# Second layer's modulation sums moved from the vector engine to the Pool engine inside the MLP loop, with loads and weight splits interleaved per unit

A Trainium2 kernel in raw Bass, reviewed for correctness before it was run.

## The reference

~~~python
import math
import jax, jax.numpy as jnp
from jax import lax
import numpy as np
D_MODEL = 1024
BATCH = 1
SEQ = 1024
DEPTH = 2
DEC_BATCH = 1
DEC_SEQ = 32
PAST_LEN = 256
CHUNK = 64
QBLOCK = 128
HEAD_DIM = 64
N_RET = 6
N_FOX = 6
N_DIFF = 6
DIFF_QK = HEAD_DIM // 2
RET_W = N_RET * HEAD_DIM
FOX_W = N_FOX * HEAD_DIM
DIFF_W = N_DIFF * HEAD_DIM
MIX_W = RET_W + FOX_W + DIFF_W
IN_W = 4 * RET_W + 3 * FOX_W + N_FOX + 3 * DIFF_W
D_FF = 4 * D_MODEL
ROPE_THETA = 10000.0
EPS = 1e-6
FORGET_BIAS = 3.0
kernel_name = 'hybrid_streaming_encoder_step'
def _split_points():
    sizes = [RET_W] * 4 + [FOX_W] * 3 + [N_FOX] + [DIFF_W] * 3
    return [int(s) for s in np.cumsum(sizes)[:-1]]
def _rmsnorm(x, g):
    xf = x.astype(jnp.float32)
    y = xf * lax.rsqrt(jnp.mean(xf * xf, axis=-1, keepdims=True) + EPS)
    return (y * g.astype(jnp.float32)).astype(x.dtype)
def _group_norm(x, g, b):
    B, L = x.shape[0], x.shape[1]
    xf = x.astype(jnp.float32)
    mu = jnp.mean(xf, axis=-1, keepdims=True)
    xc = xf - mu
    y = (xc * lax.rsqrt(jnp.mean(xc * xc, axis=-1, keepdims=True) + EPS)).reshape(B, L, -1)
    return (y * g.astype(jnp.float32) + b.astype(jnp.float32)).astype(x.dtype)
def _head_rmsnorm(x, g):
    B, L = x.shape[0], x.shape[1]
    xf = x.astype(jnp.float32)
    y = (xf * lax.rsqrt(jnp.mean(xf * xf, axis=-1, keepdims=True) + EPS)).reshape(B, L, -1)
    return (y * g.astype(jnp.float32)).astype(x.dtype)
def _rope(x, pos):
    half = x.shape[-1] // 2
    inv = ROPE_THETA ** (-jnp.arange(half, dtype=jnp.float32) / half)
    ang = pos.astype(jnp.float32)[:, None] * inv[None, :]
    shp = (1, x.shape[1]) + (1,) * (x.ndim - 3) + (half,)
    cos = jnp.cos(ang).reshape(shp)
    sin = jnp.sin(ang).reshape(shp)
    xf = x.astype(jnp.float32)
    x1, x2 = xf[..., :half], xf[..., half:]
    return jnp.concatenate([x1 * cos - x2 * sin, x1 * sin + x2 * cos], axis=-1).astype(x.dtype)
def _retention(q, k, v, s0):
    B, L, H, dk = q.shape
    C = min(CHUNK, L)
    n = L // C
    log_g = jnp.log1p(-jnp.exp2(-5.0 - jnp.arange(H, dtype=jnp.float32)))
    qc = q.astype(jnp.float32).reshape(B, n, C, H, dk)
    kc = k.astype(jnp.float32).reshape(B, n, C, H, dk) * (dk ** -0.5)
    vc = v.astype(jnp.float32).reshape(B, n, C, H, -1)
    idx = jnp.arange(C, dtype=jnp.float32)
    intra_decay = jnp.exp(log_g[:, None, None] * jnp.abs(idx[:, None] - idx[None, :]))
    scores = jnp.einsum('bnihd,bnjhd->bnhij', qc, kc) * intra_decay
    intra = jnp.einsum('bnhij,bnjhe->bnihe', scores, vc)
    k_w = jnp.exp((C - 1.0 - idx)[:, None] * log_g[None, :])
    u = jnp.einsum('bnjhd,bnjhe->nbhde', kc * k_w[:, :, None], vc)
    chunk_decay = jnp.exp(C * log_g)[:, None, None]
    def step(s, u_c):
        return chunk_decay * s + u_c, s
    s_last, s_before = lax.scan(step, s0.astype(jnp.float32), u)
    q_w = jnp.exp((idx + 1.0)[:, None] * log_g[None, :])
    cross = jnp.einsum('bnihd,nbhde->bnihe', qc * q_w[:, :, None], s_before)
    out = (intra + cross).reshape(B, L, H, -1)
    return out.astype(q.dtype), s_last
def _fox_attention(q, k, v, fq, fk, q_pos, k_pos):
    B, Lq, H, d = q.shape
    qb_len = min(QBLOCK, Lq)
    nb = Lq // qb_len
    scale = d ** -0.5
    q_blocks = q.reshape(B, nb, qb_len, H, d).transpose(1, 0, 2, 3, 4)
    f_blocks = fq.reshape(B, nb, qb_len, H).transpose(1, 0, 2, 3)
    p_blocks = q_pos.reshape(nb, qb_len)
    fk_t = jnp.transpose(fk, (0, 2, 1))[:, :, None, :]
    def block(args):
        qq, fqq, pq = args
        s = jnp.einsum('bqhd,bkhd->bhqk', qq, k, preferred_element_type=jnp.float32) * scale
        s = s + jnp.transpose(fqq, (0, 2, 1))[:, :, :, None] - fk_t
        mask = k_pos[None, :] <= pq[:, None]
        p = jax.nn.softmax(jnp.where(mask, s, -jnp.inf), axis=-1)
        return jnp.einsum('bhqk,bkhd->bqhd', p.astype(v.dtype), v)
    out = lax.map(block, (q_blocks, f_blocks, p_blocks))
    return out.transpose(1, 0, 2, 3, 4).reshape(B, Lq, H, d)
def _diff_attention(q, k, v, lam, q_pos, k_pos):
    B, Lq, H, _, dq = q.shape
    qb_len = min(QBLOCK, Lq)
    nb = Lq // qb_len
    scale = dq ** -0.5
    q_blocks = q.reshape(B, nb, qb_len, H, 2, dq).transpose(1, 0, 2, 3, 4, 5)
    p_blocks = q_pos.reshape(nb, qb_len)
    k_chunk = k_pos // CHUNK
    def block(args):
        qq, pq = args
        s = jnp.einsum('bqhcd,bkhcd->cbhqk', qq, k, preferred_element_type=jnp.float32) * scale
        mask = k_chunk[None, :] <= (pq // CHUNK)[:, None]
        p = jax.nn.softmax(jnp.where(mask, s, -jnp.inf), axis=-1)
        a = p[0] - lam * p[1]
        return jnp.einsum('bhqk,bkhd->bqhd', a.astype(v.dtype), v)
    out = lax.map(block, (q_blocks, p_blocks))
    return out.transpose(1, 0, 2, 3, 4).reshape(B, Lq, H, -1)
def _token_mixers(h, pos, k_pos, past, lam_init, w_in, b_forget, ret_norm_g, ret_norm_b,
                  lam_q1, lam_k1, lam_q2, lam_k2, diff_norm_g):
    B, L, _ = h.shape
    proj = h @ w_in
    rq, rk, rv, rg, fq, fk, fv, ff, dq, dk, dv = jnp.split(proj, _split_points(), axis=-1)
    rq = _rope(rq.reshape(B, L, N_RET, HEAD_DIM), pos)
    rk = _rope(rk.reshape(B, L, N_RET, HEAD_DIM), pos)
    rv = rv.reshape(B, L, N_RET, HEAD_DIM)
    fq = fq.reshape(B, L, N_FOX, HEAD_DIM)
    fk = fk.reshape(B, L, N_FOX, HEAD_DIM)
    fv = fv.reshape(B, L, N_FOX, HEAD_DIM)
    logf = jax.nn.log_sigmoid(ff.astype(jnp.float32) + b_forget.astype(jnp.float32))
    dq = _rope(dq.reshape(B, L, N_DIFF, 2, DIFF_QK), pos)
    dk = _rope(dk.reshape(B, L, N_DIFF, 2, DIFF_QK), pos).reshape(B, L, N_DIFF, HEAD_DIM)
    dv = dv.reshape(B, L, N_DIFF, HEAD_DIM)
    if past is None:
        s0 = jnp.zeros((B, N_RET, HEAD_DIM, HEAD_DIM), jnp.float32)
        fk_all, fv_all, logf_all, dk_all, dv_all = fk, fv, logf, dk, dv
    else:
        pfk, pfv, plogf, pdk, pdv, s0 = past
        fk_all = jnp.concatenate([pfk.astype(fk.dtype), fk], axis=1)
        fv_all = jnp.concatenate([pfv.astype(fv.dtype), fv], axis=1)
        logf_all = jnp.concatenate([plogf.astype(jnp.float32), logf], axis=1)
        dk_all = jnp.concatenate([pdk.astype(dk.dtype), dk], axis=1)
        dv_all = jnp.concatenate([pdv.astype(dv.dtype), dv], axis=1)
    r_out, s_new = _retention(rq, rk, rv, s0)
    r_out = jax.nn.silu(rg) * _group_norm(r_out, ret_norm_g, ret_norm_b)
    f_cum = jnp.cumsum(logf_all, axis=1)
    f_out = _fox_attention(fq, fk_all, fv_all, f_cum[:, -L:], f_cum, pos, k_pos)
    lq1, lk1 = lam_q1.astype(jnp.float32), lam_k1.astype(jnp.float32)
    lq2, lk2 = lam_q2.astype(jnp.float32), lam_k2.astype(jnp.float32)
    lam = jnp.exp(jnp.sum(lq1 * lk1)) - jnp.exp(jnp.sum(lq2 * lk2)) + lam_init
    d_out = _diff_attention(dq, dk_all.reshape(B, -1, N_DIFF, 2, DIFF_QK), dv_all, lam, pos, k_pos)
    d_out = _head_rmsnorm(d_out, diff_norm_g) * (1.0 - lam_init)
    mix = jnp.concatenate([r_out, f_out.reshape(B, L, FOX_W), d_out.astype(r_out.dtype)], axis=-1)
    return mix, (fk, fv, logf, dk, dv, s_new)
def _trunk_layer(x, c, pos, k_pos, past, lam_init, norm1_g, norm2_g, w_ada, b_ada, w_in, b_forget,
                 ret_norm_g, ret_norm_b, lam_q1, lam_k1, lam_q2, lam_k2, diff_norm_g, w_out, w_up, w_down):
    mod = jax.nn.silu(c) @ w_ada + b_ada
    sh1, sc1, g1, sh2, sc2, g2 = jnp.split(mod[:, None, :], 6, axis=-1)
    h = _rmsnorm(x, norm1_g) * (1.0 + sc1) + sh1
    mix, new_state = _token_mixers(h, pos, k_pos, past, lam_init, w_in, b_forget, ret_norm_g, ret_norm_b,
                                   lam_q1, lam_k1, lam_q2, lam_k2, diff_norm_g)
    x = x + g1 * (mix @ w_out)
    h = _rmsnorm(x, norm2_g) * (1.0 + sc2) + sh2
    x = x + g2 * (jnp.square(jax.nn.relu(h @ w_up)) @ w_down)
    return x, new_state
def setup_inputs(seed: int = 0) -> dict:
    key = jax.random.key(seed)
    ks = jax.random.split(key, 32)
    f32 = jnp.float32
    def nrm(k, shape, scale):
        return jax.random.normal(k, shape, f32) * scale
    return {
        'x_prompt': nrm(ks[0], (BATCH, SEQ, D_MODEL), 1.0),
        'x_sample': nrm(ks[1], (DEC_BATCH, DEC_SEQ, D_MODEL), 1.0),
        'cache_fox_k': nrm(ks[2], (DEPTH, DEC_BATCH, PAST_LEN, N_FOX, HEAD_DIM), 1.0),
        'cache_fox_v': nrm(ks[3], (DEPTH, DEC_BATCH, PAST_LEN, N_FOX, HEAD_DIM), 1.0),
        'cache_fox_logf': jax.nn.log_sigmoid(nrm(ks[4], (DEPTH, DEC_BATCH, PAST_LEN, N_FOX), 1.0) + FORGET_BIAS),
        'cache_diff_k': nrm(ks[5], (DEPTH, DEC_BATCH, PAST_LEN, N_DIFF, HEAD_DIM), 1.0),
        'cache_diff_v': nrm(ks[6], (DEPTH, DEC_BATCH, PAST_LEN, N_DIFF, HEAD_DIM), 1.0),
        'state_ret': nrm(ks[7], (DEPTH, DEC_BATCH, N_RET, HEAD_DIM, HEAD_DIM), 0.5),
        'c_prompt': nrm(ks[8], (BATCH, D_MODEL), 1.0),
        'c_sample': nrm(ks[9], (DEC_BATCH, D_MODEL), 1.0),
        'norm1_g': 1.0 + nrm(ks[10], (DEPTH, D_MODEL), 0.05),
        'norm2_g': 1.0 + nrm(ks[11], (DEPTH, D_MODEL), 0.05),
        'w_ada': nrm(ks[12], (DEPTH, D_MODEL, 6 * D_MODEL), D_MODEL ** -0.5),
        'b_ada': nrm(ks[13], (DEPTH, 6 * D_MODEL), 0.02),
        'w_in': nrm(ks[14], (DEPTH, D_MODEL, IN_W), D_MODEL ** -0.5),
        'b_forget': FORGET_BIAS + nrm(ks[15], (DEPTH, N_FOX), 0.1),
        'ret_norm_g': 1.0 + nrm(ks[16], (DEPTH, RET_W), 0.05),
        'ret_norm_b': nrm(ks[17], (DEPTH, RET_W), 0.02),
        'lam_q1': nrm(ks[18], (DEPTH, DIFF_QK), 0.1),
        'lam_k1': nrm(ks[19], (DEPTH, DIFF_QK), 0.1),
        'lam_q2': nrm(ks[20], (DEPTH, DIFF_QK), 0.1),
        'lam_k2': nrm(ks[21], (DEPTH, DIFF_QK), 0.1),
        'diff_norm_g': 1.0 + nrm(ks[22], (DEPTH, DIFF_W), 0.05),
        'w_out': nrm(ks[23], (DEPTH, MIX_W, D_MODEL), MIX_W ** -0.5),
        'w_up': nrm(ks[24], (DEPTH, D_MODEL, D_FF), D_MODEL ** -0.5),
        'w_down': nrm(ks[25], (DEPTH, D_FF, D_MODEL), D_FF ** -0.5),
        'final_g': 1.0 + nrm(ks[26], (D_MODEL,), 0.05),
    }
def reference(x_prompt, x_sample, cache_fox_k, cache_fox_v, cache_fox_logf, cache_diff_k, cache_diff_v,
              state_ret, c_prompt, c_sample, norm1_g, norm2_g, w_ada, b_ada, w_in, b_forget,
              ret_norm_g, ret_norm_b, lam_q1, lam_k1, lam_q2, lam_k2, diff_norm_g, w_out, w_up, w_down,
              final_g):
    lp = x_prompt.shape[1]
    ls = x_sample.shape[1]
    past_len = cache_fox_k.shape[2]
    p_pos = jnp.arange(lp, dtype=jnp.int32)
    s_pos = past_len + jnp.arange(ls, dtype=jnp.int32)
    s_kpos = jnp.arange(past_len + ls, dtype=jnp.int32)
    xp, xs = x_prompt, x_sample
    p_new, s_new = [], []
    for li in range(DEPTH):
        lam_init = 0.8 - 0.6 * math.exp(-0.3 * li)
        layer_w = (norm1_g[li], norm2_g[li], w_ada[li], b_ada[li], w_in[li], b_forget[li],
                   ret_norm_g[li], ret_norm_b[li], lam_q1[li], lam_k1[li], lam_q2[li], lam_k2[li],
                   diff_norm_g[li], w_out[li], w_up[li], w_down[li])
        xp, ps = _trunk_layer(xp, c_prompt, p_pos, p_pos, None, lam_init, *layer_w)
        past = (cache_fox_k[li], cache_fox_v[li], cache_fox_logf[li], cache_diff_k[li], cache_diff_v[li],
                state_ret[li])
        xs, ss = _trunk_layer(xs, c_sample, s_pos, s_kpos, past, lam_init, *layer_w)
        p_new.append(ps)
        s_new.append(ss)
    y_prompt = _rmsnorm(xp, final_g)
    y_sample = _rmsnorm(xs, final_g)
    p_fox_k = jnp.stack([s[0] for s in p_new])
    p_fox_v = jnp.stack([s[1] for s in p_new])
    p_fox_logf = jnp.stack([s[2] for s in p_new])
    p_diff_k = jnp.stack([s[3] for s in p_new])
    p_diff_v = jnp.stack([s[4] for s in p_new])
    p_ret_state = jnp.stack([s[5] for s in p_new])
    s_fox_k = jnp.stack([s[0] for s in s_new])
    s_fox_v = jnp.stack([s[1] for s in s_new])
    s_fox_logf = jnp.stack([s[2] for s in s_new])
    s_diff_k = jnp.stack([s[3] for s in s_new])
    s_diff_v = jnp.stack([s[4] for s in s_new])
    s_ret_state = jnp.stack([s[5] for s in s_new])
    return (y_prompt, y_sample, p_fox_k, p_fox_v, p_fox_logf, p_diff_k, p_diff_v, p_ret_state,
            s_fox_k, s_fox_v, s_fox_logf, s_diff_k, s_diff_v, s_ret_state)
_drawn_inputs = setup_inputs
def setup_inputs(seed=0):
    import zlib
    import numpy as np
    out = dict(_drawn_inputs(seed))
    spreads = {}
    factors = {'cache_fox_logf': 12.008,
     'ret_norm_g': 3.54,
     'ret_norm_b': 8.0,
     'lam_q1': 3.147,
     'lam_q2': 2.898,
     'lam_k2': 5.83,
     'diff_norm_g': 2.706}
    for name, (base, spread) in spreads.items():
        noise = np.random.default_rng([zlib.crc32(name.encode()), seed]).standard_normal(out[name].shape)
        drawn = base * np.exp(spread * noise) if base else spread * noise
        out[name] = __import__('jax').numpy.asarray(drawn.astype(out[name].dtype))
    for name, factor in factors.items():
        out[name] = (out[name] * factor).astype(out[name].dtype)
    return out
~~~

## The kernel before

This version passed the check below.

Parts that the change does not touch are left out, as marked.

~~~python
import numpy as np
import concourse.bass as bass
import concourse.mybir as mybir
D, FF, L = 1024, 4096, 2
TP, TS, PAST, CHUNK = 1024, 32, 256, 64
T = TP + TS
KB = D // 128
HD, PAIRS = 64, 3
GW = 352
GROUPS = T // GW
QT = 9
NKEY = T + PAST
UNIT = 1024
UNITS = [4, 3, 3]
OUT_UNITS = 4
MLP_CHUNKS, FB = 8, 4
PAIR_BASE = [0, 16, 29]
OUT_BASE = [12, 25, 38]
MLP_BASE = 42
NU = MLP_BASE + 8 * MLP_CHUNKS
ADA_CHUNKS, ADA_W, ADA_SLOTS = 8, 768, 4
EXP_AND_LN, LN_FINE = 6, 5
SQS = 6
EPS = 1e-6
NEG = -1e30
PHASES = 11
PRIME = 3
# ... lines 28 to 43 left out
PRODUCTS = key_products()
NP = len(PRODUCTS)
BLOCK_END = [i for i, p in enumerate(PRODUCTS) if p[8]]
COMPONENTS = [0, 2, 4]
ROW_STEPS = [0, 1, 2, 3, 4, "turn 0", 5, 6, 7, 8, "turn 1"]
STEPS = [[], ["gates 0", "gates 1", "gates 2"] + ROW_STEPS, ROW_STEPS]
GATE_COLUMNS = [(0, 512), (512, 512), (1024, NKEY - 1024)]
EARLY_AT = [[], [1, 2, 3, 5, 6, 7, 8], [5, 6, 7, 8]]
TURNED_TILES = [range(0, 4), range(4, 9)]
STEP_AT = [3, 4, 5, 6, 7, 8, 9, 10, 11, 12]
STORES = [0, 4, 4]
PROJ_BANK = [6, 0, 0]
MS_BANK = [6, 4, 7]
GATE_BANK = [6, 7, 3]
EARLY = [0, 1, 2]
Q_CHUNKS = [(0, 384), (384, 768), (768, T)]
K_CHUNKS = [(0, 384), (384, 768), (768, NKEY)]
# ... lines 61 to 79 left out
def build(nc, I, O):
    F32, F32R, BF = mybir.dt.float32, mybir.dt.float32r, mybir.dt.bfloat16
    ALU, ACT, AX = mybir.AluOpType, mybir.ActivationFunctionType, mybir.AxisListType
# ... lines 83 to 95 left out
    h_lo = sb("h_lo", [128, KB * T], F32R)
    w_hi = sb("w_hi", [128, 3, UNIT], F32R)
    w_lo = sb("w_lo", [128, 3, UNIT], F32R)
    raw = sb("raw", [128, 2, UNIT])
    ident = sb("ident", [128, 128])
    mean_of = sb("mean_of", [128, 128])
# ... lines 102 to 111 left out
    consts = sb("consts", [128, 4])
    cond = sb("cond", [128, KB, 2])
    cond_e = sb("cond_e", [128, KB, 2])
    mod_of = [sb(f"mod{li}", [128, 48, 2]) for li in range(L)]
# ... lines 116 to 139 left out
    sq_b, mlp_end = at("sq_b", [128, 2, GW], F32, e)
    ada_w, e = at("ada_w", [128, ADA_SLOTS, ADA_W], F32, mlp_end)
    ada_acc, _ = at("ada_acc", [128, 2, 2, ADA_W], F32, e)
    sq, e = at("sq", [128, SQS, GW], F32, region_b)
    tn, e = at("tn", [128, 2, GW], F32, e)
# ... lines 145 to 153 left out
    o_tok, e = at("o_tok", [128, QT, 128], F32, own)
    gate, e = at("gate", [128, T], F32, e)
    states, e = at("states", [128, 19, HD], F32, e)
    s_mix, e = at("s_mix", [128, 2, 128], F32, e)
    decay, e = at("decay", [128, 2, 128], F32, e)
    sq_r, _ = at("sq_r", [128, QT * 128], F32, e)
    stack_k, stack_q = [None, None], [None, None]
    e = own
    for z in range(2):
        stack_k[z], e = at(f"stack_k{z}", [128, NKEY], F32R, e)
        stack_q[z], e = at(f"stack_q{z}", [128, T], F32R, e)
    cum_bf, _ = at("cum_bf", [128, NKEY], BF, e)
    v_flat = v_tok[:].rearrange("p t y d -> p t (y d)")
    fz, e = at("fz", [6, T], F32, region_b)
    fe, e = at("fe", [6, T], F32, e)
    cum, e = at("cum", [6, NKEY], F32, e)
    cum_mid, e = at("cum_mid", [6, NKEY], BF, e)
    tri, e = at("tri", [128, 128 + 512], F32, e)
    lf_tok, e = at("lf_tok", [128, 11, 6], F32, e)
    wf_raw, e = at("wf_raw", [128, 176], F32, e)
    wf_hi, e = at("wf_hi", [128, 176], F32R, e)
    wf_lo, e = at("wf_lo", [128, 176], F32R, e)
    assert e <= own + 2 * 4 * (NKEY + T)
    ps = nc.alloc_psum_tensor("ps", [128, 8, 512], F32)
    psf = ps[:].rearrange("p b c -> p (b c)")
    def S(name):
        return nc.alloc_semaphore(name)
    passed, const_in, x_in, layer_in, act_self, dve_self, pool_hi = S("passed"), S("const_in"), S("x_in"), S("layer_in"), S("act_self"), S("dve_self"), S("pool_hi")
    act_done, dve_done = S("act_done"), S("dve_done")
    ada_in = [S(f"ada_in{i}") for i in range(ADA_SLOTS)]
    raw_in = [S("raw_in0"), S("raw_in1")]
    raw_used, w_ready, w_used = S("raw_used"), S("w_ready"), S("w_used")
    cond_exp, cond_ready = S("cond_exp"), S("cond_ready")
    ada_done, mod_ps, mod_kept, scaled_in = S("ada_done"), S("mod_ps"), S("mod_kept"), S("scaled_in")
    lam_dot, lam_exp = S("lam_dot"), S("lam_exp")
    sq_ready, sq_ready_dve, sq_used, rb_ready, tn_ready, hi_ready, lo_ready = [
        S(n) for n in ("sq_ready", "sq_ready_dve", "sq_used", "rb_ready", "tn_ready", "hi_ready", "lo_ready")]
    up_ps, up_relu, up_hi, up_lo, down_ps, down_kept, sq_kept = [
        S(n) for n in ("up_ps", "up_relu", "up_hi", "up_lo", "down_ps", "down_kept", "sq_kept")]
    out_ps, out_kept = S("out_ps"), S("out_kept")
    y_ready, y_out = S("y_ready"), S("y_out")
    f_ps, f_exp, f_ln, f_z, f_log, f_turned, f_tok, f_cum, f_rows, f_wsplit, f_in, f_cache, f_out = [
        S(n) for n in ("f_ps", "f_exp", "f_ln", "f_z", "f_log", "f_turned", "f_tok", "f_cum", "f_rows", "f_wsplit", "f_in",
                       "f_cache", "f_out")]
    M = []
    for m in range(3):
        names = ["proj", "qk_kept", "v_kept", "turned", "qkT_kept", "o_ps", "o_kept", "stat", "rstd", "normed",
                 "mix_turned", "mix_hi_kept", "mix_lo_kept", "kv_out", "cache_k", "cache_v"]
        names += [["u_ps", "state_kept", "s_ps", "s_kept", "gate_ps", "gate_exp", "gate_kept", "y_pre", "y_gated",
                   "decay_in", "state_in", "state_out"],
                  ["step", "step_used", "k_high", "q_high", "copies", "low", "parts", "st", "exped", "pv", "inverse",
                   "blocked", "framed"],
                  ["step", "step_used", "k_high", "q_high", "copies", "low", "parts", "st", "exped", "pv", "inverse",
                   "blocked", "framed", "at_zero", "fixed", "squared", "ms", "rstd_kept", "scaled"]][m]
        M.append({n: S(f"m{m}_{n}") for n in names})
    def head_of(m, a):
        return a if m == 1 else a // 2
    CONSTS = [(ident[:], "c_ident"), (mean_of[:], "c_mean"), (ident_bf[:], "c_ident_bf"), (mask_bf[:], "c_mask"),
              (sel[:], "c_sel"), (head_mean[:], "c_head_mean"), (rope_r[:], "c_rope_r"), (rope_d[:], "c_rope_d"), (kw_t[:], "c_kw"), (qw_t[:], "c_qw"),
              (cd_t[:], "c_cd"), (consts[:], "c_consts"), (final_g[:], "final_g"), (cond[:], "c")]
    LAYER = [[(ada_bias[:, li], "b_ada"), (norm_g[:, li], "norm_g"), (vec[:, li], "vec"), (bias_f[:, li:li + 1], "b_forget"),
              (lam_v[:, li], "lam"), (lam_c[:, li], "c_lam")] for li in range(L)]
    def settle(e):
        e.sem_inc(passed, 1)
    def from_layer(name, li):
        src = I[name][ds(li, 1)]
        dims = "abcdef"[:len(src.shape) - 1]
        return src.rearrange(f"o {' '.join(dims)} -> (o {dims[0]}) {' '.join(dims[1:])}")
    def pair_ap(a, n):
        src = a[ds(n, 1)]
        dims = "abcdef"[:len(src.shape) - 1]
        return src.rearrange(f"o {' '.join(dims)} -> (o {dims[0]}) {' '.join(dims[1:])}")
    def begin(e, li, p):
        e.wait_ge(act_done, li * PHASES + (p + PRIME))
        e.wait_ge(dve_done, li * PHASES + (p + PRIME))
    PASSES = [(w_hi, 0), (w_lo, 0), (w_hi, 1)]
    with nc.Block() as block:
        @block.sync
        def _(sp):
            def ada_load(li, f, u):
                g = (li * ADA_CHUNKS + f) * KB + u
                sp.wait_ge(ada_done, 2 * g + 2)
                sp.dma_start(ada_w[:, u % ADA_SLOTS, :], I["w_ada"][ds(g, 1)].rearrange(
                    "o p c -> (o p) c")).then_inc(ada_in[u % ADA_SLOTS], 16)
            def raw_load(u, s):
                sp.wait_ge(raw_used, u + (PRIME - 2))
                sp.dma_start(raw[:, s, :], I["w"][ds(u, 1)].rearrange("o p c -> (o p) c")).then_inc(raw_in[s], 16)
            for f in range(ADA_CHUNKS):
                for u in range(KB):
                    ada_load(0, f, u)
            for li in range(L):
                settle(sp)
                with sp.Fori(0, MLP_BASE // 2) as r:
                    for s in range(2):
                        raw_load(li * NU + r * 2 + s, s)
                settle(sp)
                with sp.Fori(0, MLP_CHUNKS) as f:
                    for u in range(8):
                        raw_load(f * 8 + (li * NU + MLP_BASE + u), u % 2)
                    if li + 1 < L:
                        sp.wait_ge(act_done, li * PHASES + (PRIME + 9))
                        sp.wait_ge(dve_done, li * PHASES + (PRIME + 9))
                        for u in range(KB):
                            ada_load(li + 1, f, u)
        @block.gpsimd
        def _(pool):
            pool.sem_inc(raw_used, PRIME - 1)
            def split(li, u, uc, slot, width, used):
                pool.wait_ge(raw_in[uc % 2], (li * (NU // 2) + (u - uc % 2) // 2 + 1 if isinstance(u, int) else u) * 16)
                pool.wait_ge(w_used, used)
                settle(pool)
                pool.tensor_copy(w_hi[:, slot, 0:width], raw[:, uc % 2, 0:width]).then_inc(pool_hi, 1)
                pool.wait_ge(pool_hi, 1)
                pool.sem_clear(pool_hi)
                pool.tensor_tensor(w_lo[:, slot, 0:width], raw[:, uc % 2, 0:width], w_hi[:, slot, 0:width].bitcast(F32),
                                   ALU.subtract).then_inc(w_ready, 1)
                pool.wait_ge(w_ready, li * NU + u + 1 if isinstance(u, int) else used_after[0])
                pool.sem_inc(raw_used, 1)
            def repeat(n, a):
                s = M[2]
                for c in range(3):
                    if c == 0:
                        pool.wait_ge(s["qkT_kept"], n * 9 + 9)
                        pool.wait_ge(s["cache_k"], (n + 1) * 16)
                        pool.wait_ge(s["st"], n * (4 * NP) + (a - 1) * NP)
                    row_k, row_q = {2: (32, 0), 3: (64, 32)}[a]
                    (k0, k1), (q0, q1) = K_CHUNKS[c], Q_CHUNKS[c]
                    settle(pool)
                    pool.tensor_copy(stack_k[a % 2][row_k:row_k + 32, k0:k1],
                                     kT[32 * a:32 * a + 32, k0:k1]).then_inc(pool_hi, 1)
                    pool.wait_ge(pool_hi, 1)
                    pool.sem_clear(pool_hi)
                    pool.tensor_copy(stack_q[a % 2][row_q:row_q + 32, q0:q1],
                                     qT[32 * a:32 * a + 32, q0:q1]).then_inc(s["copies"], 1)
                    pool.wait_ge(s["copies"], n * 12 + split_count(2, a, c))
            used_after = [None]
            for li in range(L):
                slots = []
                for m in range(3):
                    slots += [2, 0, 1, 1][:UNITS[m]] * PAIRS + [0, 1] * (OUT_UNITS // 2)
                for u, slot in enumerate(slots):
                    before = [v for v in range(u) if slots[v] == slot]
                    last = before[-1] + 1 if before else 0
                    split(li, u, u, slot, UNIT, li * NU + (last + 1))
                    if u >= PAIR_BASE[2] and u < OUT_BASE[2] and (u - PAIR_BASE[2]) % 3 == 2:
                        for a in (2, 3):
                            repeat(li * PAIRS + (u - PAIR_BASE[2]) // 3, a)
                settle(pool)
                with pool.Fori(0, 4 * MLP_CHUNKS) as r:
                    for s in range(2):
                        used_after[0] = li * NU + r * 2 + (MLP_BASE + s + 1)
                        split(li, li * (NU // 2) + r + (MLP_BASE // 2 + 1), s, s, UNIT,
                              li * NU + r * 2 + (MLP_BASE + s - 1 + 1))
        @block.tensor
        def _(pe):
            mm = nc.tensor.matmul
            turn = nc.tensor.transpose
            pe.sem_inc(w_used, 1)
            pe.sem_inc(sq_used, SQS)
            pe.wait_ge(const_in, 16 * len(CONSTS))
            pe.wait_ge(cond_ready, 1)
            def ada_sum(li, f, buf):
                g = li * ADA_CHUNKS + f
                pe.wait_ge(ada_done, g * (2 * KB) + (2 * KB + 2 * ADA_SLOTS))
                pe.wait_ge(mod_kept, g + 1)
                settle(pe)
                for b in range(ADA_W // 128):
                    for q in range(2):
                        last = mm(ps[:, 7, 2 * b + q:2 * b + q + 1], ada_acc[:, buf, q, b * 128:(b + 1) * 128], consts[:, 1:2],
                                  start=True, stop=True)
                last.then_inc(mod_ps, 1)
            def norm(li, c):
                for g in range(GROUPS):
                    for k in range(KB):
                        if g == 0 and k % 2:
                            pe.wait_ge(sq_ready_dve, c * 4 + (k // 2 + 1))
                        else:
                            pe.wait_ge(sq_ready, c * 20 + (k // 2 + 1 if g == 0 else g * KB + k - 3))
                        mm(ps[:, g, 0:GW], mean_of[:], sq[:, (g * KB + k) % SQS, :], start=(k == 0),
                           stop=(k == KB - 1)).then_inc(sq_used, 1)
            def pairs(m, li):
                s = M[m]
                if m:
                    begin(pe, li, [2, 5, 7][m])
                settle(pe)
                with pe.Fori(0, PAIRS) as j:
                    n = li * PAIRS + j
                    ub = li * NU + j * UNITS[m] + PAIR_BASE[m]
                    def turn_qk(t):
                        r, bank = rows(t), 4 + t % 2
# ... lines 344 to 449 left out
            def step(m, s, n, a, k):
                NC, NS = COMPONENTS[m], len(STEPS[m])
# ... lines 452 to 494 left out
            def attention(m, s, n):
                NC, NS = COMPONENTS[m], len(STEPS[m])
# ... lines 497 to 551 left out
            def out_proj(m, li):
                begin(pe, li, [3, 6, 8][m])
                c = li * 3 + m
                settle(pe)
                with pe.Fori(0, 2) as r:
                    for s in range(2):
                        pe.wait_ge(w_ready, li * NU + r * 2 + (OUT_BASE[m] + s + 1))
                        for o in range(2):
                            for g in range(GROUPS):
# ... lines 561 to 652 left out
            for li in range(L):
# ... lines 654 to 664 left out
                mlp(li)
            pe.wait_ge(act_done, L * PHASES + PRIME)
            pe.wait_ge(dve_done, L * PHASES + PRIME)
            norm(None, 2 * L)
        @block.scalar
        def _(act):
            own_ = Chain(act, act_self)
            A = nc.scalar.activation
# ... lines 673 to 688 left out
            act.wait_ge(const_in, 16 * len(CONSTS))
            A(cond_e[:], cond[:], ACT.Exp, scale=-1.0, bias=zero).then_inc(cond_exp, 1)
            def done():
                own_.restart(settle)
                settle(act)
                act.drain().then_inc(act_done, 1)
            def ada(li):
                begin(act, li, 0)
# ... lines 697 to 815 left out
            def high(m, s, n, a, c, part):
                NC = COMPONENTS[m]
# ... lines 818 to 842 left out
            def attention(m, s, n, j):
                NC = COMPONENTS[m]
# ... lines 845 to 851 left out
                def inverse(a, qb):
# ... lines 853 to 860 left out
                    if qb == 0:
                        split = a + 1 if m == 1 or a % 2 else a + 2
                        act.wait_ge(s["low"], n * (NC * 3) + 3 * split)
                        act.wait_ge(s["copies"], n * (NC * 3) + 3 * split)
                        if m == 2 and a == 2:
                            act.wait_ge(s["at_zero"], n * 3 + 3)
# ... lines 867 to 947 left out
            for li in range(L):
# ... lines 949 to 958 left out
                mlp(li)
            act.wait_ge(dve_done, L * PHASES + PRIME)
            c = 2 * L
            for g in range(GROUPS):
# ... lines 963 to 977 left out
        def _(dve):
# ... lines 979 to 991 left out
            link(v.reciprocal(cond_e[:], cond_e[:]))
            v.tensor_tensor(cond[:], cond[:], cond_e[:], ALU.mult).then_inc(cond_ready, 1)
            own_.restart(settle)
            def done():
                own_.restart(settle)
                settle(dve)
                dve.drain().then_inc(dve_done, 1)
            def ada_unit(li, f, u, buf):
                g = li * ADA_CHUNKS + f
                dve.wait_ge(ada_in[u % ADA_SLOTS], (g * (KB // ADA_SLOTS) + (u // ADA_SLOTS + 1)) * 16)
                for q in range(2):
                    w, acc = ada_w[:, u % ADA_SLOTS, :], ada_acc[:, buf, q, :]
                    if u:
                        dve.wait_ge(ada_done, g * (2 * KB) + (2 * (u - 1) + q + 1 + 2 * ADA_SLOTS))
                        v.scalar_tensor_tensor(acc, w, cond[:, u, q:q + 1], acc, ALU.mult, ALU.add).then_inc(ada_done, 1)
                    else:
                        v.tensor_scalar(acc, w, cond[:, u, q:q + 1], None, ALU.mult).then_inc(ada_done, 1)
            def ada_kept(li, f):
                n = ADA_W // 128
                dve.wait_ge(mod_ps, li * ADA_CHUNKS + f + 1)
                settle(dve)
                v.tensor_tensor(mod_of[li][:, f * n:(f + 1) * n, :] if isinstance(f, int) else mod_of[li][:, ds(f * n, n), :],
                                ps[:, 7, 0:2 * n].rearrange("p (b s) -> p b s", b=n),
                                (ada_bias[:, li, f * n:(f + 1) * n] if isinstance(f, int) else ada_bias[:, li, ds(f * n, n)])
                                .unsqueeze(2).to_broadcast([128, n, 2]), ALU.add).then_inc(mod_kept, 1)
            def lambdas():
                for li in range(L):
                    for i in range(2):
                        v.tensor_tensor_reduce(lam_p[:], lam_v[:, li, 2 * i, :], lam_v[:, li, 2 * i + 1, :], 1.0, 0.0, ALU.mult,
                                               ALU.add, lam_s[:, li, i:i + 1]).then_inc(lam_dot, 1)
                        dve.wait_ge(lam_dot, li * 2 + (i + 1))
                    own_.mark(v.tensor_scalar(vec[:, li, 2, :], vec[:, li, 2, :], lam_c[:, li, 1:2], None, ALU.mult))
# ... lines 1024 to 1027 left out
            def ada(li):
                begin(dve, li, 0)
                if li == 0:
                    dve.wait_ge(layer_in, L * 16 * len(LAYER[0]))
                    lambdas()
                    for f in range(ADA_CHUNKS):
                        for u in range(KB):
                            if f >= 2 and u == 0:
                                dve.wait_ge(mod_ps, f - 1)
                            ada_unit(0, f, u, f % 2)
                            if u == 2 and f:
                                ada_kept(0, f - 1)
                    ada_kept(0, ADA_CHUNKS - 1)
                dve.wait_ge(mod_kept, (li + 1) * ADA_CHUNKS + 1)
                for w in range(2):
                    own_.mark(v.scalar_tensor_tensor(scale_in[:, li, w, :, :], mod_of[li][:, 24 * w + 8:24 * w + 16, :], 1.0,
# ... lines 1044 to 1046 left out
            def square(c, k):
                dve.wait_ge(sq_used, c * 24 + (k + 1))
                v.tensor_tensor(sq[:, k % SQS, :], x[:, k * T:k * T + GW], x[:, k * T:k * T + GW],
                                ALU.mult).then_inc(sq_ready_dve, 1)
            def norm(li, c, which, p):
                begin(dve, li, p)
# ... lines 1053 to 1081 left out
            def rotate(m, t, bank):
# ... lines 1083 to 1086 left out
                G = 256 // (2 * half)
# ... lines 1088 to 1095 left out
                own_.mark(v.tensor_tensor(both[:, :, 1, :], src[:, :, 1, :], cos, ALU.mult))
                own_.mark(v.tensor_tensor(t2, src[:, :, 1, :], sin, ALU.mult))
                link(v.tensor_tensor(t1, src[:, :, 0, :], sin, ALU.mult))
                own_.mark(v.tensor_tensor(dst[:, :, 0, :], both[:, :, 0, :], t2, ALU.subtract))
                return v.tensor_tensor(dst[:, :, 1, :], both[:, :, 1, :], t1, ALU.add)
            def pairs(m, li):
                s = M[m]
# ... lines 1103 to 1109 left out
                settle(dve)
                with dve.Fori(0, PAIRS) as j:
                    n = li * PAIRS + j
                    if m == 1:
# ... lines 1114 to 1116 left out
                    for t in range(QT):
# ... lines 1118 to 1124 left out
                        else:
# ... lines 1126 to 1132 left out
                            else:
                                link(last)
                                for h in range(2):
                                    last = v.tensor_scalar(o_tok[0:r, t, 64 * h:64 * h + 64],
                                                           qk_tok[0:r, t % 2, 128 + 64 * h:192 + 64 * h],
                                                           kw_t[0:r, t // 8, ds(j * 2 + h, 1)], None, ALU.mult)
                                last.then_inc(s["qk_kept"], 1)
                        for k, at_ in enumerate(EARLY_AT[m]):
# ... lines 1141 to 1149 left out
            def retention(s, n, j):
# ... lines 1151 to 1154 left out
                own_.mark(v.scalar_tensor_tensor(states[:, 18, :], states[:, 17, :], cd_t[:, 1, ds(j, 1)], ps[:, 2, 0:64],
                                                 ALU.mult, ALU.add))
                for c in range(16):
                    last = v.scalar_tensor_tensor(states[:, c + 1, :], states[:, c, :], cd_t[:, 0, ds(j, 1)],
                                                  ps[:, c % 2, 64 * (c // 2):64 * (c // 2) + 64], ALU.mult, ALU.add)
                    if c < 15:
                        link(last)
                last.then_inc(s["state_kept"], 1)
                for g in range(GROUPS):
                    z = gate[:, g * GW:(g + 1) * GW]
                    dve.wait_ge(s["gate_exp"], n * 3 + (g + 1))
                    v.tensor_tensor(z, z, ps[:, GATE_BANK[g], 0:GW], ALU.mult).then_inc(s["gate_kept"], 1)
                def decayed(i):
                    t, h = divmod(i, 2)
# ... lines 1169 to 1172 left out
                    v.tensor_tensor(s_mix[0:r, i % 2, 0:r], ps[0:r, 4 + i % 2, 0:r], decay[0:r, h, 0:r],
                                    ALU.mult).then_inc(s["s_kept"], 1)
                decayed(0)
                for i in range(18):
# ... lines 1177 to 1181 left out
                    v.tensor_scalar(o_tok[0:r, t, 64 * h:64 * h + 64], ps[0:r, 6 + i % 2, 0:64],
                                    qw_t[0:r, ds(j * 2 + h, 1)], None, ALU.mult).then_inc(s["o_kept"], 1)
            def low(m, s, n, a, c):
                NC = COMPONENTS[m]
# ... lines 1186 to 1199 left out
            def step(m, s, n, a, k):
                NC, NS = COMPONENTS[m], len(STEPS[m])
# ... lines 1202 to 1227 left out
            def attention(m, s, n, j, li):
                NC, NS = COMPONENTS[m], len(STEPS[m])
                def block(a, qb):
# ... lines 1231 to 1234 left out
                    dve.wait_ge(s["inverse"], n * (NC * 3) + (o + 1))
                    last = v.tensor_tensor(dst, ps[64 * h:64 * h + 64, 6 + o % 2, 0:w], dst, ALU.mult)
                    if m == 2 and a % 2:
                        link(last)
                        last = v.scalar_tensor_tensor(y, dst, lam_n[64 * h:64 * h + 64, li:li + 1], y, ALU.mult, ALU.add)
                    last.then_inc(s["blocked"], 1)
                for a in range(EARLY[m]):
# ... lines 1242 to 1256 left out
            def post(m, s, n, j, li):
                if m == 0:
                    dve.wait_ge(s["o_kept"], n * 18 + 18)
                    o = o_tok[:].rearrange("p t (h d) -> p (t h) d", h=2)
                    sqs = sq_r[:].rearrange("p (a d) -> p a d", d=64)
                    link(v.tensor_reduce(st3[:], o, AX.X, ALU.add))
                    link(v.tensor_scalar(st3[:], st3[:], 1.0 / HD, None, ALU.mult))
                    link(v.tensor_tensor(o, o, st3[:].unsqueeze(2).to_broadcast([128, 18, 64]), ALU.subtract))
                    link(v.tensor_tensor(sqs, o, o, ALU.mult))
                    v.tensor_reduce(st1[:], sqs, AX.X, ALU.add).then_inc(s["stat"], 1)
                    dve.wait_ge(s["rstd"], n + 1)
                    v.tensor_tensor(o, o, st2[:].unsqueeze(2).to_broadcast([128, 18, 64]), ALU.mult).then_inc(s["normed"], 1)
                    for i, (bank, c0, w) in enumerate(((4, 0, 512), (5, 512, 512), (3, 1024, 32))):
                        y = sq_r[:, c0:c0 + w]
                        dve.wait_ge(s["y_pre"], n * 3 + (i + 1))
                        if i == 0:
                            dve.wait_ge(s["gate_kept"], n * 3 + 3)
                        v.tensor_tensor(y, y, gate[:, c0:c0 + w], ALU.mult).then_inc(s["y_gated"], 1)
                        dve.wait_ge(s["mix_hi_kept"], n * 3 + (i + 2))
                        v.tensor_tensor(mix_lo[:, ds(j * T + c0, w)], y, mix_hi[:, ds(j * T + c0, w)].bitcast(F32),
                                        ALU.subtract).then_inc(s["mix_lo_kept"], 1)
                    return
                for g in range(GROUPS):
                    z = qT[:, g * GW:(g + 1) * GW]
                    if m == 2:
                        dve.wait_ge(s["rstd_kept"], n * 3 + (g + 2))
                        v.scalar_tensor_tensor(z, z, vec[:, li, 2, ds(j, 1)], kT[:, g * GW:(g + 1) * GW], ALU.mult,
                                               ALU.mult).then_inc(s["scaled"], 1)
                    dve.wait_ge(s["mix_hi_kept"], n * 3 + (g + 2))
                    v.tensor_tensor(mix_lo[:, ds(j * T + g * GW, GW)], z, mix_hi[:, ds(j * T + g * GW, GW)].bitcast(F32),
                                    ALU.subtract).then_inc(s["mix_lo_kept"], 1)
            def residual(i, o, g, gain, out_sem):
                for a, b, q in segments(g):
                    xs = x[:, o + a:o + b] if isinstance(o, int) else x[:, ds(o + a, b - a)]
                    gs = gain(q)
                    last = v.scalar_tensor_tensor(xs, ps[:, i % 6, a - g * GW:b - g * GW], gs, xs, ALU.mult, ALU.add)
                last.then_inc(out_sem, 1)
            def out_proj(m, li):
                begin(dve, li, [3, 6, 8][m])
                c = li * 3 + m
                settle(dve)
                with dve.Fori(0, 2) as r:
                    for i in range(12):
                        dve.wait_ge(out_ps, c * 24 + r * 12 + (i + 1))
# ... lines 1301 to 1303 left out
            def forget(li):
# ... lines 1305 to 1310 left out
                for g in range(GROUPS):
                    last = own_.mark(v.tensor_scalar(fz[:, g * GW:(g + 1) * GW], ps[0:6, g, 0:GW], bias_f[:, li:li + 1], None, ALU.add))
                own_.wait(last)
                v.scalar_tensor_tensor(fe[:], fz[:], -1.0, fz[:], ALU.mult, ALU.max).then_inc(f_z, 1)
                dve.wait_ge(f_z, li + 1)
                link(v.tensor_scalar(fz[:], fz[:], 0.0, None, ALU.min))
# ... lines 1317 to 1321 left out
                    last = v.tensor_copy(lf_tok[0:r, t, :], ps[0:r, 3, 8 * t:8 * t + 6])
                last.then_inc(f_tok, 1)
                dve.wait_ge(f_cum, li + 1)
                own_.mark(v.tensor_copy(cum[:, 0:TP], psf[0:6, 4 * 512:4 * 512 + TP]))
                own_.mark(v.tensor_copy(cum[:, TP:T], ps[0:6, 6, PAST:PAST + TS]))
                link(v.tensor_copy(cum[:, T:NKEY], ps[0:6, 6, 0:PAST]))
                link(v.tensor_copy(cum_bf[0:6, :], cum[:]))
                link(v.tensor_tensor(cum[:], cum[:], cum_bf[0:6, :], ALU.subtract))
                own_.mark(v.tensor_copy(cum_bf[32:38, :], cum[:]))
                link(v.tensor_copy(cum_mid[:], cum[:]))
                link(v.tensor_tensor(cum_bf[64:70, :], cum[:], cum_mid[:], ALU.subtract))
                done()
            def mlp(li):
                begin(dve, li, 10)
                settle(dve)
                with dve.Fori(0, MLP_CHUNKS) as f:
                    n = li * MLP_CHUNKS + f
                    for b in range(FB):
                        for g in range(GROUPS):
                            i = b * 3 + g
                            dve.wait_ge(up_relu, n * 12 + (i + 1))
                            v.tensor_tensor(sq_b[:, i % 2, :], relu_b[:, i % 2, :], relu_b[:, i % 2, :],
                                            ALU.mult).then_inc(sq_kept, 1)
                            dve.wait_ge(sq_kept, n * 12 + (i + 1))
                            dve.wait_ge(up_hi, n * 12 + (i + 1))
                            c0 = b * T + g * GW
                            v.tensor_tensor(act_lo[:, c0:c0 + GW], sq_b[:, i % 2, :], act_hi[:, c0:c0 + GW].bitcast(F32),
                                            ALU.subtract).then_inc(up_lo, 1)
                    dve.wait_ge(up_lo, n * 12 + 13)
                    for i in range(24):
                        dve.wait_ge(down_ps, n * 24 + (i + 1))
                        b, g = divmod(i, 3)
                        residual(i, b * T, g, lambda q: mod_of[li][:, 40 + b, q:q + 1], down_kept)
                        if li + 1 < L and i % 2 == 0 and i < 2 * KB:
                            if i == 0:
                                dve.wait_ge(mod_ps, (li + 1) * ADA_CHUNKS + f)
                            ada_unit(li + 1, f, i // 2, 0)
                    dve.wait_ge(down_kept, n * 24 + 30)
                    if li + 1 < L:
                        ada_kept(li + 1, f)
                done()
            for li in range(L):
                ada(li)
                norm(li, li * 2, 0, 1)
                pairs(0, li)
                out_proj(0, li)
                forget(li)
                pairs(1, li)
                out_proj(1, li)
                pairs(2, li)
                out_proj(2, li)
                norm(li, li * 2 + 1, 1, 9)
                mlp(li)
            dve.wait_ge(act_done, L * PHASES + PRIME)
            for k in range(1, KB, 2):
                square(2 * L, k)
            for g in range(GROUPS):
                dve.wait_ge(rb_ready, 2 * L * 3 + g + 1)
                for k in range(KB):
                    xs = x[:, k * T + g * GW:k * T + (g + 1) * GW]
                    v.scalar_tensor_tensor(xs, xs, final_g[:, k:k + 1], rb[:, g % 2, :], ALU.mult, ALU.mult).then_inc(
                        y_ready, 1)
def tables():
    f = np.float32
    pos = np.concatenate([np.arange(TP), PAST + np.arange(TS), np.zeros(96)]).astype(f)
    def rope(half):
        inv = f(10000.0) ** (-np.arange(half, dtype=f) / f(half))
        ang = pos[:, None] * inv[None, :]
        both = np.stack([np.cos(ang), np.sin(ang)], 1).astype(f)
        return np.ascontiguousarray(both.reshape(QT, 128, 2, half).transpose(1, 0, 2, 3))
# ... lines 1392 to 1409 left out
    consts = np.tile(np.array([[EPS, 1.0, 0.0, 0.0]]), (128, 1))
    consts[64:67, 3], consts[96:98, 3] = -1.0, 1.0
    lam = np.array([0.8 - 0.6 * np.exp(-0.3 * li) for li in range(L)])
    c_lam = np.tile(np.stack([lam, 1.0 - lam], 1)[:, None, :], (1, 128, 1))
# ... lines 1414 to 1420 left out
def laid_out(i):
# ... lines 1422 to 1432 left out
    a["c"] = c(cc.reshape(2, KB, 128).transpose(2, 1, 0))
    ada = i["w_ada"].reshape(L, KB, 128, ADA_CHUNKS, ADA_W).transpose(0, 3, 1, 2, 4)
    a["w_ada"] = c(ada.reshape(L * ADA_CHUNKS * KB, 128, ADA_W))
    w = unit(i["w_in"][:, :, :4 * 384 + 3 * 384], 128)
    wd = unit(i["w_in"][:, :, 7 * 384 + 6:], 128)
# ... lines 1438 to 1441 left out
    order += [wd[:, [6 + j, j, 3 + j]] for j in range(3)] + [outs[2]]
    up = unit(i["w_up"], 128).reshape(L, MLP_CHUNKS, 4, 128, UNIT)
    down = i["w_down"].reshape(L * MLP_CHUNKS, FB, 128, 4, 256).transpose(0, 3, 2, 1, 4)
    down = down.reshape(L, MLP_CHUNKS, 4, 128, UNIT)
    order += [np.concatenate([up, down], 2).reshape(L, 8 * MLP_CHUNKS, 128, UNIT)]
    a["w"] = c(np.concatenate(order, 1).reshape(L * NU, 128, UNIT))
    wf = i["w_in"][:, :, 7 * 384:7 * 384 + 6].reshape(L, KB, 128, 6).transpose(0, 2, 1, 3).reshape(L, 128, 48)
    a["w_forget"] = c(np.concatenate([wf, np.zeros((L, 128, 128), np.float32)], 2))
# ... lines 1450 to 1464 left out
OUTPUTS = {"y": (128, KB, T), "k0": (L * 3, 128, T), "k1": (L * 3, 128, T), "v_p0": (L * 3, 128, 8, 128),
           "v_p1": (L * 3, 128, 8, 128), "v_s0": (L * 3, TS, 128), "v_s1": (L * 3, TS, 128), "logf": (L, 6, T),
           "state_p": (L * 3, 128, HD), "state_s": (L * 3, 128, HD)}
def kernel(**inputs):
    import concourse.bacc as bacc
    from concourse.bass_utils import run_bass_kernel_spmd
    nc = bacc.Bacc("TRN2", target_bir_lowering=False, num_devices=1)
    arrays = {**laid_out(inputs), **tables()}
    I = {n: nc.dram_tensor(f"in_{n}", a.shape, mybir.dt.from_np(a.dtype), kind="ExternalInput").ap()
         for n, a in arrays.items()}
    O = {n: nc.dram_tensor(f"out_{n}", s, mybir.dt.float32, kind="ExternalOutput").ap() for n, s in OUTPUTS.items()}
# ... lines 1476 to 1489 left out
    logf = r["logf"].transpose(0, 2, 1)
    sp, ss = (r[n].reshape(L, 1, 6, HD, HD) for n in ("state_p", "state_s"))
    (fkp, fvp, fks, fvs), (dkp, dvp, dks, dvs) = parts
    c = np.ascontiguousarray
    return tuple(c(z) for z in (y[None, :TP], y[None, TP:], fkp, fvp, logf[:, None, :TP], dkp, dvp, sp,
                                fks, fvs, logf[:, None, TP:], dks, dvs, ss))
~~~

## The change

During the first layer's MLP, the vector engine also accumulated the next layer's `w_ada` products between its residual updates. The change gives that work to Pool, as a `tensor_scalar` product into the spare half of `ada_acc` followed by a `tensor_tensor` add into the first half. Pool's loop becomes one trip per MLP chunk with eight weight splits, each followed by one modulation unit, and the sync engine issues its loads in the same order. This takes sixteen 768-wide operations per chunk off the vector engine.

~~~diff
--- before.py
+++ after.py
@@ -183,9 +183,9 @@
     ada_in = [S(f"ada_in{i}") for i in range(ADA_SLOTS)]
     raw_in = [S("raw_in0"), S("raw_in1")]
     raw_used, w_ready, w_used = S("raw_used"), S("w_ready"), S("w_used")
     cond_exp, cond_ready = S("cond_exp"), S("cond_ready")
-    ada_done, mod_ps, mod_kept, scaled_in = S("ada_done"), S("mod_ps"), S("mod_kept"), S("scaled_in")
+    ada_done, ada_part, mod_ps, mod_kept = S("ada_done"), S("ada_part"), S("mod_ps"), S("mod_kept")
     lam_dot, lam_exp = S("lam_dot"), S("lam_exp")
     sq_ready, sq_ready_dve, sq_used, rb_ready, tn_ready, hi_ready, lo_ready = [
         S(n) for n in ("sq_ready", "sq_ready_dve", "sq_used", "rb_ready", "tn_ready", "hi_ready", "lo_ready")]
     up_ps, up_relu, up_hi, up_lo, down_ps, down_kept, sq_kept = [
@@ -249,12 +249,12 @@
                 settle(sp)
                 with sp.Fori(0, MLP_CHUNKS) as f:
                     for u in range(8):
                         raw_load(f * 8 + (li * NU + MLP_BASE + u), u % 2)
-                    if li + 1 < L:
-                        sp.wait_ge(act_done, li * PHASES + (PRIME + 9))
-                        sp.wait_ge(dve_done, li * PHASES + (PRIME + 9))
-                        for u in range(KB):
+                        if li + 1 < L:
+                            if u == 0:
+                                sp.wait_ge(act_done, li * PHASES + (PRIME + 9))
+                                sp.wait_ge(dve_done, li * PHASES + (PRIME + 9))
                             ada_load(li + 1, f, u)
         @block.gpsimd
         def _(pool):
             pool.sem_inc(raw_used, PRIME - 1)
@@ -285,8 +285,23 @@
                     pool.sem_clear(pool_hi)
                     pool.tensor_copy(stack_q[a % 2][row_q:row_q + 32, q0:q1],
                                      qT[32 * a:32 * a + 32, q0:q1]).then_inc(s["copies"], 1)
                     pool.wait_ge(s["copies"], n * 12 + split_count(2, a, c))
+            def ada_unit(li, f, u):
+                g = li * ADA_CHUNKS + f
+                pool.wait_ge(ada_in[u % ADA_SLOTS], (g * (KB // ADA_SLOTS) + (u // ADA_SLOTS + 1)) * 16)
+                w = ada_w[:, u % ADA_SLOTS, :]
+                if u:
+                    pool.wait_ge(ada_done, g * (2 * KB) + (2 * u + 2 * ADA_SLOTS))
+                for q in range(2):
+                    settle(pool)
+                    last = pool.tensor_scalar(ada_acc[:, 1 if u else 0, q, :], w, cond[:, u, q:q + 1], None, ALU.mult)
+                    last.then_inc(ada_part if u else ada_done, 1)
+                for q in range(2 if u else 0):
+                    pool.wait_ge(ada_part, ((li - 1) * ADA_CHUNKS + f) * (2 * KB - 2) + (2 * (u - 1) + q + 1))
+                    settle(pool)
+                    pool.tensor_tensor(ada_acc[:, 0, q, :], ada_acc[:, 0, q, :], ada_acc[:, 1, q, :],
+                                       ALU.add).then_inc(ada_done, 1)
             used_after = [None]
             for li in range(L):
                 slots = []
                 for m in range(3):
@@ -298,13 +313,17 @@
                     if u >= PAIR_BASE[2] and u < OUT_BASE[2] and (u - PAIR_BASE[2]) % 3 == 2:
                         for a in (2, 3):
                             repeat(li * PAIRS + (u - PAIR_BASE[2]) // 3, a)
                 settle(pool)
-                with pool.Fori(0, 4 * MLP_CHUNKS) as r:
-                    for s in range(2):
-                        used_after[0] = li * NU + r * 2 + (MLP_BASE + s + 1)
-                        split(li, li * (NU // 2) + r + (MLP_BASE // 2 + 1), s, s, UNIT,
-                              li * NU + r * 2 + (MLP_BASE + s - 1 + 1))
+                with pool.Fori(0, MLP_CHUNKS) as f:
+                    for u in range(8):
+                        used_after[0] = f * 8 + (li * NU + MLP_BASE + u + 1)
+                        split(li, f * 4 + (li * (NU // 2) + MLP_BASE // 2 + u // 2 + 1), u % 2, u % 2, UNIT,
+                              f * 8 + (li * NU + MLP_BASE + u))
+                        if li + 1 < L:
+                            if u == 0:
+                                pool.wait_ge(mod_ps, f + (li + 1) * ADA_CHUNKS)
+                            ada_unit(li + 1, f, u)
         @block.tensor
         def _(pe):
             mm = nc.tensor.matmul
             turn = nc.tensor.transpose
@@ -1351,12 +1370,8 @@
                     for i in range(24):
                         dve.wait_ge(down_ps, n * 24 + (i + 1))
                         b, g = divmod(i, 3)
                         residual(i, b * T, g, lambda q: mod_of[li][:, 40 + b, q:q + 1], down_kept)
-                        if li + 1 < L and i % 2 == 0 and i < 2 * KB:
-                            if i == 0:
-                                dve.wait_ge(mod_ps, (li + 1) * ADA_CHUNKS + f)
-                            ada_unit(li + 1, f, i // 2, 0)
                     dve.wait_ge(down_kept, n * 24 + 30)
                     if li + 1 < L:
                         ada_kept(li + 1, f)
                 done()
~~~

## The check

The check is the build for the chip, then a run in the instruction-level simulator with its race detector on. The run must end, and the outputs must be finite and agree with the reference within bounds. The ways it can end:

A. it passes
B. a data race: two accesses to the same memory (SBUF, PSUM or DRAM) that nothing orders, a PSUM bank conflict among them
C. a semaphore race: a wait that different increments can meet, or an increment or clear that is not ordered with a wait and can change what the wait sees
D. deadlock or hang: instructions wait on each other for ever, whether the build finds the cycle, the simulator stops, or the run times out
E. NaN or inf turns up in an output or on the way
F. wrong values: finite, but they differ from the reference by more than the check allows
G. a read of memory that was never written or still holds another tile's data, or an access out of bounds
H. the build refuses the kernel: no space, an operand or instruction that the hardware rules do not allow, or a check of the builder such as low-precision accumulation
I. the chip stops the program with an error

## The review, before the run

**Weight-split counts in the new Pool loop.** With r = 4f + u//2 and s = u%2, the `raw_in` target `f * 4 + (li * (NU // 2) + MLP_BASE // 2 + u // 2 + 1)` equals the old one. The `w_used` target `f * 8 + (li * NU + MLP_BASE + u)` and `used_after` also equal the old values. Slots and raw halves stay u % 2. Safe.

**`ada_done`.** Its waits assume a prime of 2·`ADA_SLOTS` = 8 (the increment itself is not shown). Each unit adds 2: through the products for u = 0 and through the adds otherwise. Before unit u, Pool waits for 16g + 2u + 8, which is exactly the completion of unit u−1. That orders both the accumulator read and the reuse of the product half. PE's wait for 16g + 24 is all eight units. Layer 0's increments come from the vector engine. Pool's first follows `pool.wait_ge(mod_ps, f + (li + 1) * ADA_CHUNKS)`, and PE raised that only after seeing all of layer 0's counts, so the two producers never mix.

**`ada_part`.** It gains 14 per chunk (u = 1..7, two each), and the wait is 14f + 2(u−1) + q + 1. The q = 0 wait happens while the q = 1 product may be in flight. This needs in-order completion on one engine. The old vector code leaned on the same property with `ada_done`, and the Trainium skill's GPSIMD Engine Reference has an instruction complete only when all eight cores are done. Every dependent Pool pair here has a semaphore wait.

**`ada_acc`.** PE reads half 0 for chunk f−1 before `mod_ps` reaches 8 + f, and Pool's u = 0 write waits for that. Half 1 was last read by PE in layer 0, covered by `mod_ps` ≥ 8. `cond` is ordered through the same wait, because PE waited on `cond_ready`.

**`ada_w`.** Load g waits for 2g + 2, so unit g−4 is finished. For u > 0, `ada_done` rises only after Pool waited on `ada_part`, so the slot's reader is done before the overwrite.

**Deadlock.** The sync engine runs r0 a0 r1 a1 …; Pool runs s0 A0 s1 A1 …. r_u needs s_{u−2}; a_u needs A_{u−4}; each is earlier in Pool's order. A_7 sits behind s7, which needs unit 5 used by PE, after down result 11. The old vector code ran unit 7 after down result 14, so PE's sum of that chunk cannot come before result 14, and there is no cycle. A_0 of chunk f waits for PE's sum of chunk f−1, whose eight splits and units are all issued already. In the first trip the sync engine waits after one raw load for phases 0 to 8, which need only units below 42, all loaded by then.

**Earlier start, the least trusted place.** The vector engine used to touch `ada_acc` after `begin(dve, li, 10)`. Pool may now write it during the second norm, gated only by the load's `PRIME + 9` wait. The layout is partly hidden. `ada_acc` follows `ada_w` directly, beyond `mlp_end`, while `sq` and `tn` start at `region_b`. An overlap touching `ada_acc` is unlikely. The attention tiles sharing these bytes are finished by phase 8.

**After the loop.** `ada_kept(li + 1, f)` still waits on `mod_ps`, so later phases inherit Pool's completion through PE. The last layer skips all of the new work.

**Operands and numerics.** All operands are SBUF fp32 on 128 partitions; Pool never touches PSUM. The multiply-add becomes product plus add. u = 0 initialises half 0, and half 1 is written before it is read. `scaled_in` is dropped; no visible line uses it.

A 87%, B 3%, C 2%, D 3%, E 0.5%, F 1%, G 0.5%, H 2.5%, I 0.5%.

Forecast: A

## The result

The version passed the check. It also gave the right result on a Trainium2 chip.

## An earlier try

An earlier version of this change deadlocked:

~~~text
DeadlockException: Deadlock detected!
simulate(): machine quiescent with 6 timeline(s) still parked — deadlock:
  core 0 I-1108: parked on SemWait { wait: SyncWait { sync_type: semaphore, id: 109, ant_name: Some("ada_in0"), wait_mode: sem_ge_reg, wait_value: None, wait_reg: Some("Pool_tmp_1105") }, receive_overhead_ns: 8 }
  core 0 I-12069: parked on SemWait { wait: SyncWait { sync_type: semaphore, id: 133, ant_name: Some("up_ps"), wait_mode: sem_ge_reg, wait_value: None, wait_reg: Some("Activation_tmp_12066") }, receive_overhead_ns: 4 }
  core 0 I-16395: parked on SemWait { wait: SyncWait { sync_type: semaphore, id: 134, ant_name: Some("up_relu"), wait_mode: sem_ge_reg, wait_value: None, wait_reg: Some("DVE_tmp_16392") }, receive_overhead_ns: 7 }
  core 0 I-16397: parked on DeviceAcquire { device: Engine { engine: DVE, component: WAIT_STAGE }, role: OTHER, parts: DeviceParts { mask: 65535, mode: 0 } }
  core 0 I-19110: parked on SemWait { wait: SyncWait { sync_type: semaphore, id: 115, ant_name: Some("raw_used"), wait_mode: sem_ge_reg, wait_value: None, wait_reg: Some("SP_tmp_318") }, receive_overhead_ns: 0 }
[cut]
~~~

From that version to this one:

~~~diff
--- before.py
+++ after.py
@@ -244,22 +244,22 @@
             for li in range(L):
                 settle(sp)
                 with sp.Fori(0, MLP_BASE // 2) as r:
                     for s in range(2):
                         raw_load(li * NU + r * 2 + s, s)
                 settle(sp)
                 with sp.Fori(0, MLP_CHUNKS) as f:
                     for u in range(8):
                         raw_load(f * 8 + (li * NU + MLP_BASE + u), u % 2)
-                    if li + 1 < L:
-                        sp.wait_ge(act_done, li * PHASES + (PRIME + 9))
-                        sp.wait_ge(dve_done, li * PHASES + (PRIME + 9))
-                        for u in range(KB):
+                        if li + 1 < L:
+                            if u == 0:
+                                sp.wait_ge(act_done, li * PHASES + (PRIME + 9))
+                                sp.wait_ge(dve_done, li * PHASES + (PRIME + 9))
                             ada_load(li + 1, f, u)
         @block.gpsimd
         def _(pool):
             pool.sem_inc(raw_used, PRIME - 1)
             def split(li, u, uc, slot, width, used):
                 pool.wait_ge(raw_in[uc % 2], (li * (NU // 2) + (u - uc % 2) // 2 + 1 if isinstance(u, int) else u) * 16)
                 pool.wait_ge(w_used, used)
                 settle(pool)
                 pool.tensor_copy(w_hi[:, slot, 0:width], raw[:, uc % 2, 0:width]).then_inc(pool_hi, 1)
~~~

## Which parts matter

Each of these was run through the same check:

- the change without its part at lines 253 to 256 (from `if li + 1 < L:`) of the kernel before: deadlocked ("DeadlockException: Deadlock detected! / simulate(): machine quiescent with 6 timeline(s) still parked — deadlock: /   core 0 I-1108: parked on SemWait { wait: SyncWait { sync_type: semaphore, id: 109, ant_name: Some("ada_in0"), wait_mode: sem_ge_reg, wait_value: None, wait_reg: Some("Pool_tmp_1105") }, receive_overhead_ns: 8 }")
- the change without its part at lines 302 to 306 (from `with pool.Fori(0, 4 * MLP_CHUNKS) as r:`) of the kernel before: deadlocked ("DeadlockException: Deadlock detected! / simulate(): machine quiescent with 6 timeline(s) still parked — deadlock: /   core 0 I-1098: parked on SemWait { wait: SyncWait { sync_type: semaphore, id: 114, ant_name: Some("raw_in1"), wait_mode: sem_ge_reg, wait_value: None, wait_reg: Some("Pool_tmp_1079") }, receive_overhead_ns: 8 }")

## Why

**The order of loads against Pool's order.** This is where the earlier try failed.

Pool's order in a trip is s0, A0, s1, A1, and so on, where s is a `split` and A an `ada_unit`. In the earlier try the sync engine's order was r0 to r7 and only then a0 to a7. `raw_load` waits for `raw_used, u + (PRIME - 2)`, that is unit + 1, and Pool starts the count at 2.

In the first trip, r3 is unit 45 and needs 46. After s0 (unit 42) the count is 2 + 43 = 45, so r3 needs s1.

- In Pool's code A0 stands before s1. A0 needs (8·2 + 1)·16 = 272 on `ada_in0`, and layer 0 left 256, so it waits for a0.
- In the sync engine's code r3 stands before a0, and r3 waits for s1.

That is a cycle. The tool shows both ends: Pool parked on `ada_in0` and SP on `raw_used`. Leaving out the part at lines 253 to 256 restores the old order, and as much of its message as is shown is the same.

With `ada_load(li + 1, f, u)` inside the loop over u, a0 is issued right after r0. By the time r3 is due, every load that Pool needs up to s1 (r0, a0, r1) has gone out. Likewise a4 needs only A0.

**The loop on Pool's side.** With the part at lines 302 to 306 left out, nobody raises `ada_done` for layer 1, since the vector engine's units are gone. Layer 0 leaves 136, taking the prime of 8 that the formulas imply. Load a4 has g = 68 and needs 138. In the sync engine's code a4 stands before r5, so Pool's s5 never gets its data. The tool shows Pool parked on `raw_in1`, the odd slot, which fits. SP's place is counted here; it does not appear in the part of that message that is shown.

**PE against Pool.** Down unit 5 ends at result 11, and s7 needs it used: `w_used` ≥ 49 in the first trip, starting from 1. A7 follows s7. In the version before, the vector engine ran unit 7 after down result 14, so PE's sum had to come later still. A7 therefore does not wait for anything behind PE's sum of its own chunk.

**`ada_done` and `ada_part`.** Each unit adds two to `ada_done`: through the products for u = 0 and through the adds otherwise. The load wait of 2g + 2 therefore still means that unit g−4 has finished with its slot. If the products of u > 0 had also raised `ada_done`, that wait would no longer mean this (not run). `ada_part` gains 14 per chunk, and the wait 14f + 2(u−1) + q + 1 matches.

**`ada_acc`.** `pool.wait_ge(mod_ps, f + (li + 1) * ADA_CHUNKS)` holds u = 0 until PE has read the previous sums. Without it nothing shown keeps Pool from overwriting half 0 under PE's matmuls (not run). `pool.wait_ge(ada_done, g * (2 * KB) + (2 * u + 2 * ADA_SLOTS))` protects the product half between units.

**Earlier start.** Pool may now write `ada_acc` during the second norm. The race detector found nothing, and the values agreed.

**Not settled.** The place of PE's sum in the MLP, the prime of `ada_done` and part of the layout are in lines left out. The `mod_ps` wait and the `ada_part` count were not removed singly. No timing is shown, so whether the move pays is open.

## On a chip

The version gave the right result on a Trainium2 chip, so here the pass carried over. A simulator pass alone may leave open how the eight Pool cores run against each other, since by the Trainium skill's GPSIMD Engine Reference program order does not hold one core back for another; in the code every dependent Pool pair in `ada_unit` has a semaphore wait between its two instructions. Nothing shown tells how often it was run on the chip or how fast.

## The review in hindsight

The forecast was right. The deciding step was to write both engines' orders side by side: "The sync engine runs r0 a0 r1 a1 …; Pool runs s0 A0 s1 A1 …". The sync engine's half of that alternation is what the earlier try lacked.

The reason given after it is thinner than it looks: "r_u needs s_{u−2}; a_u needs A_{u−4}; each is earlier in Pool's order". That sentence is equally true of the version that deadlocked. The test that separates the two is the other direction: all that Pool must pass to reach s_{u−2} has to need only loads issued before r_u. With a0 placed after r7, r3 needs s1, s1 sits behind A0, and A0 needs a0. The review had both orders on the page and did not take this last step in words.

Its argument about A_7, down result 11 and down result 14 closed the second possible cycle without seeing PE's hidden code, by using the version that had passed. It named the earlier start of the `ada_acc` writes as the least trusted place; the runs that failed did so over the load order and, with Pool's units left out, over the missing `ada_done` counts, and none of them varied the earlier start by itself.

## What to carry to other kernels

When work moves to an engine that already consumes a stream of loads, list the issuer's order and the consumer's order side by side. For each load that waits for a buffer, check that everything the consumer must pass before freeing that buffer needs only loads issued earlier. Here the same loads deadlocked when grouped at the end of the trip and ran when interleaved in the consumer's order. Moving the producer of a counted semaphore also means checking that the new engine raises every count its waiters expect.
